# A change to a kernel

A Trainium2 kernel in raw Bass. Each change is traced through the code before it is run; then its result is given, and at the end why.

## The inputs

From the reference program:

~~~python
D_MODEL = 2048
BATCH = 1
SEQ = 512
DEPTH = 1
HEAD_DIM = 64
D_RWKV = 1024
D_FOX = D_MODEL - D_RWKV
H_RWKV = D_RWKV // HEAD_DIM
H_FOX = D_FOX // HEAD_DIM
D_DECAY_LORA = 64
D_AAA_LORA = 64
D_GATE_LORA = 160
D_FF = 4 * D_MODEL
D_PLE = 256
Q_BLOCK = 128
NORM_EPS = 1e-6
GN_EPS = 64e-5
N_SHIFT = 3 * D_RWKV + D_DECAY_LORA + D_AAA_LORA + D_GATE_LORA
D_IN = N_SHIFT + 3 * D_FOX + H_FOX
RWKV_SPLITS = [D_RWKV, 2 * D_RWKV, 3 * D_RWKV, 3 * D_RWKV + D_DECAY_LORA, 3 * D_RWKV + D_DECAY_LORA + D_AAA_LORA]
FOX_SPLITS = [D_FOX, 2 * D_FOX, 3 * D_FOX]
kernel_name = "hybrid_rwkv7_fox_parallel_heads"
_drawn_inputs = setup_inputs
def setup_inputs(seed: int = 0) -> dict:
    key = jax.random.key(seed)
    ks = jax.random.split(key, 32)
    f32 = jnp.float32
    def nrm(k, shape, scale):
        return jax.random.normal(k, shape, f32) * scale
    L = DEPTH
    return {
        "x": nrm(ks[0], (BATCH, SEQ, D_MODEL), 1.0),
        "p": nrm(ks[1], (DEPTH, BATCH, SEQ, D_PLE), 1.0),
        "norm_mix": 1.0 + nrm(ks[2], (L, D_MODEL), 0.02),
        "w_in": nrm(ks[3], (L, D_MODEL, D_IN), D_MODEL ** -0.5),
        "mu_shift": 0.5 + nrm(ks[4], (L, N_SHIFT), 0.1),
        "w0": nrm(ks[5], (L, D_RWKV), 0.5),
        "w2": nrm(ks[6], (L, D_DECAY_LORA, D_RWKV), D_DECAY_LORA ** -0.5),
        "a0": nrm(ks[7], (L, D_RWKV), 0.1),
        "a2": nrm(ks[8], (L, D_AAA_LORA, D_RWKV), D_AAA_LORA ** -0.5),
        "g2": nrm(ks[9], (L, D_GATE_LORA, D_RWKV), D_GATE_LORA ** -0.5),
        "k_k": 0.85 + nrm(ks[10], (L, D_RWKV), 0.02),
        "k_a": 1.0 + nrm(ks[11], (L, D_RWKV), 0.02),
        "r_k": nrm(ks[12], (L, H_RWKV, HEAD_DIM), 0.1),
        "gn_w": 1.0 + nrm(ks[13], (L, D_RWKV), 0.02),
        "gn_b": nrm(ks[14], (L, D_RWKV), 0.02),
        "b_f": 3.0 + nrm(ks[15], (L, H_FOX), 1.0),
        "q_norm": 1.0 + nrm(ks[16], (L, HEAD_DIM), 0.02),
        "k_norm": 1.0 + nrm(ks[17], (L, HEAD_DIM), 0.02),
        "w_out": nrm(ks[18], (L, D_MODEL, D_MODEL), D_MODEL ** -0.5),
        "norm_mlp": 1.0 + nrm(ks[19], (L, D_MODEL), 0.02),
        "w_ff1": nrm(ks[20], (L, D_MODEL, D_FF), D_MODEL ** -0.5),
        "w_ff2": nrm(ks[21], (L, D_FF, D_MODEL), D_FF ** -0.5),
        "norm_ple": 1.0 + nrm(ks[22], (L, D_MODEL), 0.02),
        "w_ple_gate": nrm(ks[23], (L, D_MODEL, D_MODEL), D_MODEL ** -0.5),
        "w_ple_proj": nrm(ks[24], (L, D_PLE, D_MODEL), D_PLE ** -0.5),
        "norm_final": 1.0 + nrm(ks[25], (D_MODEL,), 0.02),
    }
def setup_inputs(seed=0):
    import zlib
    import numpy as np
    out = dict(_drawn_inputs(seed))
    spreads = {}
    factors = {'norm_mix': 3.358,
     'a0': 2.994,
     'k_k': 200.0,
     'k_a': 5.58,
     'gn_w': 58.112,
     'gn_b': 62.768,
     'q_norm': 32.492,
     'k_norm': 37.654,
     'norm_mlp': 11.604,
     'norm_ple': 200.0,
     'norm_final': 20.369,
     'p': 8.0,
     'w_ple_gate': 8.0,
     'w_ple_proj': 8.0}
    for name, (base, spread) in spreads.items():
        noise = np.random.default_rng([zlib.crc32(name.encode()), seed]).standard_normal(out[name].shape)
        drawn = base * np.exp(spread * noise) if base else spread * noise
        out[name] = __import__('jax').numpy.asarray(drawn.astype(out[name].dtype))
    for name, factor in factors.items():
        out[name] = (out[name] * factor).astype(out[name].dtype)
    return out
~~~

## The kernel

This version passes the check below. Parts that the changes do not touch are left out, as marked.

~~~python
import numpy as np
from contextlib import ExitStack
import concourse.bass as bass
from concourse import mybir
F32 = mybir.dt.float32
F32R = mybir.dt.float32r
ALU = mybir.AluOpType
ACT = mybir.ActivationFunctionType
AX = mybir.AxisListType
P = 128
D = 2048
T = 512
KT = D // P
HD = 64
DR = 1024
NPAIR = DR // P
# ... lines 17 to 19 left out
C = 64
NC = T // C
# ... lines 22 to 24 left out
UK = KT // 2
NEG = -1e30
# ... lines 27 to 35 stand in the diff
    c = np.zeros((P, C_COLS), np.float32)
    p = np.arange(P)
    j = p % C
    t = np.arange(C)
    c[:, C_ID:C_ID + P] = np.eye(P)
    c[:, C_ONE:C_ONE + P] = 1.0
    c[:, C_MASK:C_MASK + C] = t[None, :] > j[:, None]
    c[:, C_MASK + C:C_MASK + 2 * C] = t[None, :] >= j[:, None]
    for n in range(6):
        b = 1 << n
        c[:, C_LVL + n * C:C_LVL + (n + 1) * C] = (
            (j[:, None] // (2 * b) == t[None, :] // (2 * b)) & (j[:, None] % (2 * b) < b) & (t[None, :] % (2 * b) >= b))
    c[:, C_BLK:C_BLK + P] = (p[:, None] // HD == p[None, :] // HD) / HD
    c[:, C_HEAD:C_HEAD + 2] = p[:, None] // HD == np.arange(2)[None, :]
    c[:, C_EYE2:C_EYE2 + C] = t[None, :] == j[:, None]
    c[:, C_LVT:C_LVT + C] = (j[:, None] == t[None, :] + 1) & (j[:, None] % 2 == 1)
# ... lines 52 to 56 left out
def build(nc, x, p, norm_mix, w_in, mu_shift, w0, w2, a0, a2, g2, k_k, k_a, r_k, gn_w, gn_b, b_f, q_norm,
# ... lines 58 to 60 left out
    def sg(name):
        if name not in sems:
            sems[name] = ctx.enter_context(nc.semaphore(name))
        return sems[name]
    def sb(name, shape, where, dt=F32):
        n = 4
        for s in shape[1:]:
            n *= s
        t = nc.alloc_sbuf_tensor_at(name, shape, dt, offset=where[0])
        where[0] += (n + 63) // 64 * 64
        return t
# ... lines 72 to 79 left out
    h_end = top[0]
# ... lines 81 to 91 left out
    def const(c, n, parts=slice(0, P)):
        return cst[parts, c:c + n]
    ident, ones, eye2 = const(C_ID, P), const(C_ONE, P), const(C_EYE2, C)
    head_of = const(C_HEAD, 2)
    acc = [nc.alloc_psum_tensor(f"acc{i}", [P, T], F32) for i in range(2)]
    bank = [nc.alloc_psum_tensor(f"bank{i}", [P, T], F32) for i in range(6)]
    def dram(name, shape):
        return nc.dram_tensor(name, shape, F32, kind="Internal").ap()
# ... lines 100 to 102 left out
    ab_d = dram("ab_d", (P, NC, 4, NPAIR, C))
    v_d = dram("v_d", (NC, P, NPAIR, C))
# ... lines 105 to 125 left out
    at = [arena]
    xin = sb("xin", [P, 4, T // P, P], at)
    prow = sb("prow", [P, 2, P], at)
    at = [arena]
# ... lines 130 to 170 left out
    at = [once_at]
# ... lines 172 to 176 left out
    f2 = sb("f2", [16, T], at)
    f3 = sb("f3", [16, T], at)
# ... lines 179 to 196 stand in the diff
    assert at[0] <= arena
    at = [arena]
    st = sb("st", [P, 2, NPAIR, C], at)
    after_state = at[0]
    y_all = sb("y_all", [P, NPAIR, T], at)
    yb = sb("yb", [P, NPAIR, T], at)
    g2a = sb("g2a", [P, DR], at)
    g2b = sb("g2b", [32, DR], at)
    after_y = at[0]
# ... lines 206 to 212 stand in the diff
    def low(b):
        return m3(b[:, 0:H * C], H)
    def by_time(t):
        return t.rearrange("p (h j) t -> p j h t", h=2)
    keep = [h_end - 3 * 2048 - 256 - 2048]
# ... lines 218 to 220 left out
    ec = sb("ec", [P, NPAIR, NC], keep)
    assert side_end <= h_end - 3 * 2048 - 256 - 2048, side_end - h_end
    assert keep[0] <= h_end and at[0] <= h_end - 3 * 2048 - 256 - 2048, (at[0], h_end)
    at = [arena]
    spread4 = sb("spread4", [8, 4, P], at)
    assert at[0] <= after_state
# ... lines 227 to 232 stand in the diff
    at = [(nc.sbuf_base + 63) // 64 * 64]
    p_in = sb("p_in", [P, T // P, DPLE], at)
# ... lines 235 to 247 left out
    assert top[0] <= nc.sbuf_usable_end, (top[0], nc.sbuf_usable_end)
# ... lines 249 to 254 left out
    with nc.Block() as block:
        @block.sync
        def _(sp):
            def unit(slot, src, n):
                sp.wait_ge(sg("w_split"), n + 1)
                sp.dma_start(w_raw[:, slot, :, :], src).then_inc(sg(f"w_landed{slot}"), 16)
# ... lines 261 to 266 left out
            sp.dma_start(cst[:, :], consts[:, 0:C_RESET]).then_inc(sg("constants_landed"), 16)
# ... lines 268 to 294 left out
            def load_pair(i):
                sp.wait_ge(sg("ev_free0"), i * 48 + 80)
                sp.sem_inc(sg("sp_waits_taken"), 1)
                sp.wait_ge(sg("ev_free1"), i * 48 + 64)
                sp.sem_inc(sg("sp_waits_taken"), 1)
                sp.wait_ge(sg("side_inputs_used"), i + 1)
                for t, dst in enumerate((kin, rin, vin, qin, k_in)):
                    dst = dst[:, 1:] if t < 3 else dst[:, :]
                    sp.dma_start(dst, z_d[bass.ds(i * Z_PAIR + (2 + t), 1), :, :].rearrange("a p t -> (a p) t")).then_inc(sg("side_landed"), 16)
# ... lines 304 to 306 left out
                for k in range(2):
                    sp.dma_start(ncb[:, k, :], c_d[bass.ds(i * 2 + k, 1), :].broadcast_to([P, T])).then_inc(sg("side_landed"), 16)
# ... lines 309 to 317 left out
            for dst, src in ((xin_wa[:, 1:], z_d[0]), (xin_g[:, 1:], z_d[1]), (xin_h[:, 1:], zo_d[0:32, :]),
# ... lines 319 to 321 left out
                sp.dma_start(dst, src).then_inc(sg("once_landed"), 16)
# ... lines 323 to 333 left out
            load_pair(NPAIR - 1)
            load_fox_v(NPAIR - 1)
# ... lines 336 to 354 stand in the diff
            for k in range(4):
                if k == 2:
# ... lines 357 to 361 left out
            with sp.Fori(0, FG) as g:
                for view, m0, row, cc in ((ff1_v, 0, 0, D), (ff2_v, KT, KT, 0)):
                    with sp.Fori(0, KT // 2) as i:
                        for b in range(2):
                            for s in range(2):
                                r0 = s * UK
                                src = (view[:, r0:r0 + UK, bass.ds(g * D + i * (2 * P) + b * P, P)] if cc else
# ... lines 369 to 394 left out
        def _(pe):
            pe.sem_inc(sg("unit_done"), 2)
# ... lines 397 to 403 stand in the diff
                    pe.wait_ge(sg("w_split"), n + s + 3)
                    for k in range(UK):
# ... lines 406 to 409 left out
                        mm(dst, wh, hi[:, kt, :], start=kt == 0, stop=False)
                        mm(dst, wh, lo[:, kt, :], start=False, stop=False)
                        last = mm(dst, wl, hi[:, kt, :], start=False, stop=kt == KT - 1)
# ... lines 413 to 423 left out
            def spread_sumsq(n):
                pe.wait_ge(sg("squares_summed"), 2 + KT * (n + 1))
                mm(bank[3][:, :], ones, sumsq[:, :], start=True, stop=True).then_inc(sg("sumsq_spread"), 1)
            pe.wait_ge(sg("constants_landed"), 16)
            pe.wait_ge(sg("gain_landed"), 16)
            mm(bank[0][:, 0:16], prow[0:16, 0, :], ident[0:16, 0:16], start=True, stop=True).then_inc(sg("gain_transposed"), 1)
# ... lines 430 to 454 left out
            def logits(i, k):
                ph = slice(k * HD, (k + 1) * HD)
# ... lines 457 to 464 left out
            def weigh_values(i, k):
                ph = slice(k * HD, (k + 1) * HD)
# ... lines 467 to 470 left out
            def side(i, at):
                if at == 2:
# ... lines 473 to 476 left out
                    mm(bank[1][:, :], wa_in[64:128, :], tx[64:128, :], start=True, stop=True).then_inc(sg("lora_multiplied"), 1)
# ... lines 478 to 500 left out
                if at == 7:
                    pe.wait_ge(sg("rk_ready"), i + 1)
                    mm(bank[1][:, :], const(C_BLK, P), t2[:, :], start=True, stop=True).then_inc(sg("bonus_summed"), 1)
# ... lines 504 to 518 left out
            for at in (2, 3, 4, 5, 7, 7.5, 8, 10.5, 11.5):
# ... lines 520 to 611 stand in the diff
                        pe.wait_ge(sg("y_scaled"), NB * (i - 1) + n + 1)
                    mm(bank[n][:, :], const(C_BLK, P), y_all[:, NB * i + n, :], start=True, stop=True).then_inc(sg("mean_done"), 1)
                def gate(n):
                    if i:
                        pe.wait_ge(sg("y_finished"), NB * (i - 1) + n + 1)
                    else:
                        pe.wait_ge(sg("sa_ready"), 2 * NC)
                    f = slice((NB * i + n) * P, (NB * i + n + 1) * P)
                    mm(gate_banks[n][:, :], g2a[:, f], sga[:, :], start=True, stop=False)
                    mm(gate_banks[n][:, :], g2b[:, f], sgb[:, :], start=False, stop=True).then_inc(sg("gates_done"), 1)
# ... lines 622 to 636 left out
                for n in range(NB):
                    mm(bank[n][:, :], spread4[:, n, :], hrt[:, :], start=True, stop=True).then_inc(sg("head_spread"), 1)
# ... lines 639 to 655 left out
            def embed(i, b):
# ... lines 657 to 659 left out
                for k in range(2):
                    mm(bank[b][:, :], pw_hi[:, b, k, :], p_hi[:, k, :], start=k == 0, stop=False)
                    mm(bank[b][:, :], pw_hi[:, b, k, :], p_lo[:, k, :], start=False, stop=False)
                    last = mm(bank[b][:, :], pw_lo[:, b, k, :], p_hi[:, k, :], start=False, stop=k == 1)
# ... lines 664 to 667 left out
            with pe.Fori(0, KT // 4) as i:
                for b in range(4):
# ... lines 670 to 672 left out
                        last = nc.tensor.transpose(bank[2 + b][:, q * P:(q + 1) * P], hn[:, b, q * P:(q + 1) * P], ident)
# ... lines 674 to 680 stand in the diff
            act.sem_inc(sg("out_ready"), 4)
            for b in range(4):
                act.sem_inc(sg(f"out_stored{b}"), 16)
            A = nc.scalar.activation
            def settled():
                act.sem_inc(sg("act_waits_taken"), 1)
            def hi_unit(s, i, m, outer=0, a_turn=2):
                act.wait_ge(sg(f"w_landed{s}"), i * (16 * a_turn) + outer * 16 + 16 * (m + 3))
                act.wait_ge(sg("unit_done"), i * (2 * a_turn) + outer * 2 + (Z_ODD + 2 * m + s + 1))
                A(w_hi[:, s, :, :], w_raw[:, s, :, :], ACT.Copy).then_inc(sg("w_hi_ready"), 1)
# ... lines 691 to 695 left out
            def fold(hi, gain, f, n, b, gains=True):
                act.wait_ge(sg("h_ready"), n + 1)
                if gains:
                    A(hi[:, bass.ds(f, 1), :], h[:, bass.ds(f, 1), :], ACT.Copy, scale=pc(gain, f)).then_inc(sg("operand_hi_ready"), 1)
# ... lines 700 to 706 left out
            A(par[:, 0:16], bank[0][:, 0:16], ACT.Copy).then_inc(sg("gain_ready"), 1)
# ... lines 708 to 711 left out
            for s in range(2):
                act.wait_ge(sg(f"w_landed{s}"), 32)
                act.wait_ge(sg("unit_done"), s + 1)
                A(w_hi[:, s, :, 0:48], w_raw[:, s, :, 0:48], ACT.Copy).then_inc(sg("w_hi_ready"), 1)
# ... lines 716 to 718 left out
            A(par[:, 16:], bank[4][:, 16:160], ACT.Copy).then_inc(sg("parameters_ready"), 1)
# ... lines 720 to 769 left out
            def side(i, at):
                if at == 1:
                    act.wait_ge(sg("side_landed"), i * 144 + 144)
                    for k, src in enumerate((qin, k_in)):
                        A(sq[:, k, :], src[:, :], ACT.Square).then_inc(sg("qk_squares_ready"), 1)
# ... lines 775 to 781 left out
                if at == 3:
                    act.wait_ge(sg("head_rows_done"), i + 1)
                    A(hrt[0:6, :], bank[5][0:6, :], ACT.Copy).then_inc(sg("head_rows_ready"), 1)
# ... lines 785 to 788 left out
                if at == 4:
                    act.wait_ge(sg("exps_ready"), i * 3 + 1)
                    settled()
                    A(ec[:, bass.ds(i, 1), :], e_in[:, :].rearrange("p (a c t) -> p a c t", a=1, c=NC)[:, :, :, C - 1], ACT.Copy).then_inc(sg("ends_ready"), 1)
                if at == 5:
                    act.wait_ge(sg("fv_done"), i + 1)
                    A(vtm[:, :, :], bank[0][:, :].rearrange("p (q n) -> p q n", q=4), ACT.Copy).then_inc(sg("fv_ready"), 1)
# ... lines 796 to 800 left out
                if at == 8:
                    act.wait_ge(sg("features_made"), i + 1)
                    act.dma_start(ab_d[:, :, :, bass.ds(i, 1), :].rearrange("p c k a t -> p (c k) (a t)"), ab[:, :, :, :].rearrange("p c k t -> p (c k) t")).then_inc(sg("features_stored"), 16)
                    act.dma_start(v_d[:, :, bass.ds(i, 1), :].rearrange("c p a t -> p c (a t)"), vs[:, :].rearrange("p (c t) -> p c t", c=NC)).then_inc(sg("features_stored"), 16)
# ... lines 805 to 810 left out
                if at == 12:
                    act.wait_ge(sg("heads_done"), i * 2 + 2)
                    act.wait_ge(sg("fox_stored"), i * 16 + 16)
                    A(og[:, :], bank[1][:, :], ACT.Copy).then_inc(sg("fox_taken"), 1)
# ... lines 815 to 817 left out
            with act.Fori(0, NPAIR - 1) as i:
# ... lines 819 to 848 stand in the diff
                    A(squares[n], y_all[:, NB * i + n, :], ACT.Square).then_inc(sg("y_squares_ready"), 1)
# ... lines 850 to 852 left out
                A(hrt[:, :], bank[5][0:8, :], ACT.Copy).then_inc(sg("head_rows_ready"), 1)
                if i == 0:
                    act.wait_ge(sg("output_landed"), 16 * 11)
                for n in range(NB):
                    A(a_hi[:, NPAIR + NB * i + n, :], yf[:, NB * i + n, :], ACT.Copy).then_inc(sg("operand_hi_ready"), 1)
                    act.wait_ge(sg("y_scaled"), NB * i + n + 1)
                    y = y_all[:, NB * i + n, :]
                    A(y, y, ACT.Identity, bias=pc("gn_b", NB * i + n), scale=pc("gn_w", NB * i + n)).then_inc(sg("y_affine"), 1)
                    for k in {0: (), NB - 1: (NB - 2, NB - 1)}.get(n, (n - 1,)):
                        act.wait_ge(sg("y_finished"), NB * i + k + 1)
                        A(a_hi[:, NB * i + k, :], y_all[:, NB * i + k, :], ACT.Copy).then_inc(sg("operand_hi_ready"), 1)
            stage(M_OUT, KT, body=lambda i, b: fold(b_hi, "norm_mlp", 2 * i + b, 2 * i + (b + KT), b))
            def hidden(g):
                def body(i, b):
                    act.wait_ge(sg("relu_squared"), 2 * i + g * KT + (b + 1))
                    settled()
                    A(a_hi[:, bass.ds(2 * i + b, 1), :], sq[:, b:b + 1, :], ACT.Copy).then_inc(sg("operand_hi_ready"), 1)
# ... lines 870 to 878 left out
            def prepare():
                root(2)
                act.wait_ge(sg("p_transposed"), 1)
                for k in range(2):
                    A(p_t[:, k, :], bank[k][:, :], ACT.Copy).then_inc(sg("p_taken"), 1)
                act.wait_ge(sg("p_taken"), 2)
                A(p_hi[:, :, :], p_t[:, :, :], ACT.Copy).then_inc(sg("p_hi_ready"), 1)
# ... lines 886 to 917 left out
        def _(dve):
# ... lines 919 to 922 left out
            chain = [0, 0, 0]
# ... lines 924 to 1048 left out
            def side(i, at):
# ... lines 1050 to 1054 left out
                if at == 2:
# ... lines 1056 to 1058 left out
                    V.tensor_scalar(means[:, :, 2:6], sums[:, :, 2:6], 1.0 / HD, EPS, ALU.mult, ALU.add).then_inc(sg("head_means_ready"), 1)
# ... lines 1060 to 1092 left out
                if at == 8:
# ... lines 1094 to 1096 left out
                    dve.sem_inc(sg("side_inputs_used"), 1)
# ... lines 1098 to 1100 left out
                pair_tiles(i, 2 + Z_PAIR, side)
            unchained(NPAIR - 1, end)
# ... lines 1103 to 1162 stand in the diff
                    dve.wait_ge(sg("mean_done"), NB * i + n + 1)
                    V.tensor_tensor(y, y, bank[n][:, :], ALU.subtract).then_inc(sg("y_centred"), 1)
                dve.wait_ge(sg("head_sums_done"), NPAIR + i + 1)
                V.tensor_scalar(hs[:, :], bank[5][:, 0:32], 1.0 / HD, GN_EPS, ALU.mult, ALU.add).then_inc(sg("head_means_ready"), 1)
                dve.wait_ge(sg("head_roots_ready"), NPAIR + i + 1)
                V.reciprocal(hr[:, :], hr[:, :]).then_inc(sg("head_inverse_ready"), 1)
                def finish(k):
                    y = y_all[:, NB * i + k, :]
                    dve.wait_ge(sg("y_affine"), NB * i + k + 1)
                    then(V.tensor_tensor(y, y, yb[:, NB * i + k, :], ALU.add))
                    dve.wait_ge(sg("gates_done"), NB * i + k + 1)
                    V.tensor_tensor(y, y, gate_banks[k][:, :], ALU.mult).then_inc(sg("y_finished"), 1)
                def split(k):
                    dve.wait_ge(sg("operand_hi_ready"), KT + 2 * NB * i + min(2 * k + 3, 2 * NB))
                    V.tensor_tensor(a_lo[:, NB * i + k, :], y_all[:, NB * i + k, :], a_hi[:, NB * i + k, :].bitcast(F32),
# ... lines 1178 to 1190 left out
            def grow(i, b):
                V.tensor_tensor(h[:, bass.ds(2 * i + b, 1), :], h[:, bass.ds(2 * i + b, 1), :], acc[b][:, :].rearrange("p (a t) -> p a t", a=1),
                                ALU.add).then_inc(sg("acc_taken"), 1)
            def grown(hi, lo, gain, n_h, n_op, n_acc):
                def body(i, b):
                    grow(i, b)
                    dve.wait_ge(sg("acc_taken"), 2 * i + (n_acc + b + 3))
                    dve.sem_inc(sg("h_ready"), 1)
# ... lines 1199 to 1202 left out
            def hidden(g):
                def body(i, b):
                    V.scalar_tensor_tensor(ev[:, b, :], acc[b][:, :], 0.0, rstd[:, :], ALU.max, ALU.mult).then_inc(sg("acc_taken"), 1)
# ... lines 1206 to 1262 left out
        def _(pool):
            G = nc.gpsimd
            pool.sem_inc(sg("squares_summed"), 2)
            G.memset(prow[:, :, :], 0.0).then_inc(sg("rows_cleared"), 1)
            def sums(n):
                if n:
                    pool.wait_ge(sg("sumsq_spread"), n)
                G.memset(sumsq[:, :], 0.0).then_inc(sg("sumsq_cleared"), 1)
                pool.wait_ge(sg("sumsq_cleared"), n + 1)
                with pool.Fori(0, KT // 2) as i:
                    for b in range(2):
                        pool.wait_ge(sg("squares_ready"), 2 * i + (n * KT + b + 1))
                        G.tensor_tensor(sumsq[:, :], sumsq[:, :], sq[:, b, :], ALU.add).then_inc(sg("squares_summed"), 1)
# ... lines 1276 to 1281 left out
            for b, r in enumerate((slice(0, 32), slice(32, 48))):
# ... lines 1283 to 1285 left out
            for t in (kin, rin, vin, xin_wa, xin_g, xin_h):
                G.memset(t[:, 0:1], 0.0).then_inc(sg("first_columns_zero"), 1)
            with pool.Fori(0, Z_TILES // 2) as i:
                for b in range(2):
                    pool.wait_ge(sg("acc_taken"), 2 * i + (b + 3))
                    pool.dma_start(z_d[bass.ds(2 * i + b, 1), :, :].rearrange("a p t -> (a p) t"), ev[:, b, :]).then_inc(sg(f"ev_free{b}"), 16)
# ... lines 1292 to 1313 stand in the diff
_INS = ["x", "p", "norm_mix", "w_in", "mu_shift", "w0", "w2", "a0", "a2", "g2", "k_k", "k_a", "r_k", "gn_w", "gn_b",
        "b_f", "q_norm", "k_norm", "w_out", "norm_mlp", "w_ff1", "w_ff2", "norm_ple", "w_ple_gate", "w_ple_proj",
        "norm_final"]
def kernel(**inputs):
# ... lines 1318 to 1321 left out
    for name in _INS + ["consts"]:
        a = constants() if name == "consts" else np.ascontiguousarray(inputs[name])
        arrays[f"in_{name}"] = a
        args.append(nc.dram_tensor(f"in_{name}", a.shape, mybir.dt.from_np(a.dtype), kind="ExternalInput").ap())
    args.append(nc.dram_tensor("out", (1, T, D), F32, kind="ExternalOutput").ap())
# ... lines 1327 to 1329 left out
~~~

## The check

Each version is built for the chip and then run in the instruction-level simulator with its race detector on. The run must end, and the outputs must be finite and agree with the reference within bounds. A version can fail by a data race, a semaphore race, a deadlock, NaN or inf, wrong values, a read of memory that it has not written, or a refusal by the build. The simulator fills memory that was never written with NaN and refuses most reads of bytes that still belong to an earlier tile.

## Change 1, to the kernel above

~~~diff
--- before.py
+++ after.py
@@ -27,9 +27,9 @@
 Z_TILES = 50
 Z_PAIR = 6
 Z_COLUMNS = (DR, 0, 2 * DR, N_SHIFT, N_SHIFT + DR, N_SHIFT + 2 * DR)
-C_ID, C_ONE, C_MASK, C_LVL = 0, 128, 256, 384
-C_BLK, C_HEAD, C_CAUS = 768, 896, 898
-C_EYE2, C_LVT, C_RESET = 1026, 1090, 1154
+C_ID, C_ONE, C_MASK, C_LVT, C_LVL = 0, 128, 256, 384, 448
+C_BLK, C_HEAD, C_CAUS = 832, 960, 962
+C_EYE2, C_RESET = 1090, 1154
 C_SPREAD = C_RESET + T
 C_COLS = C_SPREAD + 4 * P
 def constants():
@@ -179,18 +179,14 @@
     bf = sb("bf", [16, 1], at)
     assert at[0] <= side_end
     at = [(nc.sbuf_base + 63) // 64 * 64]
-    x4 = [sb(f"x4{b}", [P, 4, NPAIR, C], at) for b in range(2)]
-    vc = [sb(f"vc{b}", [P, NPAIR, C], at) for b in range(2)]
-    gb = sb("gb", [P, NPAIR, 2, C], at)
-    gk = sb("gk", [P, NPAIR, 2, C], at)
-    nm = sb("nm", [P, 5, NPAIR, C], at)
-    xs = sb("xs", [P, 2, NPAIR, C], at)
-    xt = sb("xt", [P, NPAIR, C], at)
+    NX = 3
+    x4 = [sb(f"x4{b}", [P, 4, NPAIR, C], at) for b in range(NX)]
+    vc = [sb(f"vc{b}", [P, NPAIR, C], at) for b in range(NX)]
+    gb = sb("gb", [P, 2, NPAIR, 2, C], at)
+    gk = sb("gk", [P, 2, NPAIR, 2, C], at)
+    xx = sb("xx", [P, 3, NPAIR, C], at)
+    xf = sb("xf", [P, NPAIR, C], at)
     qt = sb("qt", [P, NPAIR, C], at)
-    bt = sb("bt", [P, NPAIR, C], at)
-    ktm = sb("ktm", [P, NPAIR, C], at)
-    vt = sb("vt", [P, NPAIR, C], at)
-    r2 = sb("r2", [P, NPAIR, C], at)
     rr = sb("rr", [P, NPAIR, C], at)
     sa = sb("sa", [P, NPAIR, C], at)
     sn = sb("sn", [P, NPAIR, C], at)
@@ -206,7 +202,7 @@
     assert at[0] <= h_end, at[0] - h_end
     H = NPAIR // 2
     pairs = [slice(g * H, (g + 1) * H) for g in range(2)]
-    gram, wide, side_by, whole = bank[0:2], bank[2:4], acc, bank[4:6]
+    p_b, x_b, t_b, w_b = bank[0:2], bank[2:4], acc, bank[4:6]
     heads = (slice(0, HD), slice(HD, P))
     def m3(b, n=NPAIR):
         return b.rearrange("p (n t) -> p n t", n=n)
@@ -227,6 +223,9 @@
     at = [after_y]
     yf = sb("yf", [P, NPAIR, T], at)
     assert at[0] <= arena_h
+    nm = sb("nm", [P, 5, NPAIR, C], at)
+    tm = sb("tm", [P, 2, 3, NPAIR, C], at)
+    assert at[0] <= h_end - 3 * 2048 - 256 - 2048, (at[0], h_end)
     NB = 4
     gate_banks = [bank[4], acc[0], acc[1], bank[5]]
     squares = [sq[:, 0, :], sq[:, 1, :], ev[:, 0, :], ev[:, 1, :]]
@@ -336,19 +335,19 @@
             sp.wait_ge(sg("features_stored"), 48 * NPAIR + 48)
             sp.wait_ge(sg("unit_done"), 2 + Z_ODD + 2 * Z_TILES)
             def load_chunk(c):
-                sp.dma_start(x4[c % 2][:, :, :, :], ab_d[:, c, :, :, :]).then_inc(sg(f"chunk_landed{c % 2}"), 16)
-                sp.dma_start(vc[c % 2][:, :, :], v_d[c]).then_inc(sg(f"chunk_landed{c % 2}"), 16)
-            load_chunk(0)
-            load_chunk(1)
+                sp.dma_start(x4[c % NX][:, :, :, :], ab_d[:, c, :, :, :]).then_inc(sg(f"chunk_landed{c % NX}"), 16)
+                sp.dma_start(vc[c % NX][:, :, :], v_d[c]).then_inc(sg(f"chunk_landed{c % NX}"), 16)
+            for c in range(NX):
+                load_chunk(c)
             sp.wait_ge(sg("fox_stored"), 16 * NPAIR + 16)
             for k in range(4):
                 sp.dma_start(yb[:, 2 * k:2 * k + 2, :], bonus_d[2 * k:2 * k + 2, :, :].rearrange("n p t -> p n t")).then_inc(sg("output_landed"), 16)
             sp.dma_start(g2a[:, :], g2[0, 0:P, :]).then_inc(sg("output_landed"), 16)
             sp.dma_start(g2b[:, :], g2[0, P:P + 32, :]).then_inc(sg("output_landed"), 16)
-            for c in range(2, NC):
-                sp.wait_ge(sg("y_multiplied"), c)
+            for c in range(NX, NC):
+                sp.wait_ge(sg("y_multiplied"), c - NX + 1)
                 load_chunk(c)
-            sp.wait_ge(sg("y_taken"), 2 * NC + 2)
+            sp.wait_ge(sg("y_taken"), 2 * NC)
             sp.dma_start(spread4[:, :, :], consts[0:8, C_SPREAD:C_SPREAD + 4 * P].rearrange("p (s n) -> p s n", s=4)).then_inc(sg("output_landed"), 16)
             for k in range(4):
                 sp.dma_start(yf[:, 2 * k:2 * k + 2, :], fox_d[2 * k:2 * k + 2, :, :].rearrange("n p t -> p n t")).then_inc(sg("output_landed"), 16)
@@ -397,7 +396,6 @@
             pe.sem_inc(sg("x_transposed"), 4)
             pe.sem_inc(sg("ple_done"), 2)
             pe.sem_inc(sg("final_transposed"), 4)
-            pe.sem_inc(sg("y_multiplied"), 1)
             mm = nc.tensor.matmul
             def gemm(dst, hi, lo, n, width=P, ready=None, beside=None):
                 for s in range(2):
@@ -520,92 +518,114 @@
                 side(NPAIR - 1, at)
             pe.wait_ge(sg("state_cleared"), 1)
             pe.wait_ge(sg("fox_taken"), NPAIR + 1)
-            def within(g, dst, lhs, rhs):
+            ROWS, TURNED = 0, 1
+            def within(dst, lhs, rhs, a, b, start=True, stop=True):
                 for j in range(H):
-                    for tp in heads:
-                        last = mm(low(dst)[tp, j, :], lhs(tp, g * H + j), rhs(tp, g * H + j), start=True, stop=True)
+                    for q in range(2):
+                        for g in range(2):
+                            i, o = heads[q ^ (g & a)], heads[q ^ (g & b)]
+                            last = mm(low(dst[g])[o, j, :], lhs(i, g * H + j), rhs(i, g * H + j),
+                                      start=start and (stop or j == 0), stop=stop)
                 return last
-            def to_time(dst, lhs, rhs, n=C):
+            def to_time(dst, lhs, rhs, n=C, at=0, b=ROWS, start=True):
+                for j in range(H):
+                    for q in range(2):
+                        for g, ph in enumerate(heads):
+                            o = heads[q ^ (g & b)]
+                            last = mm(dst[g][o, at + j * n:at + (j + 1) * n], lhs(ph, 2 * j + q), rhs(ph, 2 * j + q),
+                                      start=start, stop=start or j == H - 1)
+                return last
+            def to_features(dst, lhs, rhs, start=False, stop=False):
                 for j in range(H):
                     for q, tp in enumerate(heads):
                         for g, ph in enumerate(heads):
-                            last = mm(dst[g][tp, j * n:(j + 1) * n], lhs(ph, 2 * j + q), rhs(ph, 2 * j + q), start=True, stop=True)
-                return last
-            def to_features(dst, lhs, rhs, start=True):
-                for j in range(H):
-                    for q, tp in enumerate(heads):
-                        for g, ph in enumerate(heads):
-                            last = mm(low(dst[q])[ph, j, :], lhs(tp, g * H + j), rhs(tp, g * H + j), start=start and j == 0, stop=not start and j == H - 1)
+                            last = mm(low(dst[q])[ph, j, :], lhs(tp, g * H + j), rhs(tp, g * H + j), start=start and j == 0, stop=stop and j == H - 1)
                 return last
             def turn(dst, src):
                 for j in range(H):
                     last = nc.tensor.transpose(dst[:, j * P:(j + 1) * P], src[:, 2 * j:2 * j + 2, :].rearrange("p n t -> p (n t)"), ident)
                 last.then_inc(sg("turned"), 1)
-            def chunk(c):
-                x, v = x4[c % 2], vc[c % 2]
-                state = st[:, c % 2, :, :]
-                def wait(name, n, k, g=1):
-                    pe.wait_ge(sg(name), 2 * (c * n + k) - 1 + g)
-                def feature(n):
-                    return n % 2 * H + n // 2
-                pe.wait_ge(sg(f"chunk_landed{c % 2}"), 32 * (c // 2 + 1))
-                to_time(gram, lambda ph, n: x[ph, 2, n, :], lambda ph, n: x[ph, 0:2, n, :], P).then_inc(sg("products_done"), 1)
-                pe.wait_ge(sg("y_taken"), 2 * c + 2)
-                to_time(side_by, lambda ph, n: x[ph, 0, n, :], lambda ph, n: x[ph, 2, n, :]).then_inc(sg("n_turned"), 1)
+            def feature(n):
+                return n % 2 * H + n // 2
+            def products(c):
+                x = x4[c % NX]
+                pe.wait_ge(sg(f"chunk_landed{c % NX}"), 32 * (c // NX + 1))
+                to_time(p_b, lambda ph, n: x[ph, 2, n, :], lambda ph, n: x[ph, 0:2, n, :], P).then_inc(sg("products_done"), 1)
+                to_time(t_b, lambda ph, n: x[ph, 0, n, :], lambda ph, n: x[ph, 2, n, :])
+                to_time(t_b, lambda ph, n: x[ph, 2, n, :], lambda ph, n: x[ph, 0, n, :], at=H * C, b=TURNED).then_inc(sg("begun"), 1)
+                if c > 1:
+                    pe.wait_ge(sg("y_taken"), 2 * c)
+                turn(w_b[0], vc[c % NX][:, :, :])
+                turn(w_b[1], x[:, 2, :, :])
+                if c > 0:
+                    pe.wait_ge(sg("inverse_ready"), 2 * c)
+                to_time(x_b, lambda ph, n: x[ph, 3, n, :], lambda ph, n: x[ph, 0:2, n, :], P).then_inc(sg("products_done"), 1)
+                pe.wait_ge(sg("turns_taken"), 3 * c + 1)
+                turn(w_b[0], x[:, 3, :, :])
+            def first(c, lv):
+                pe.wait_ge(sg("n_ready"), 5 * c + lv)
+                if lv == 1:
+                    pe.wait_ge(sg("begun_ready"), 2 * c + 2)
+                else:
+                    pe.wait_ge(sg("xt_ready"), 2 * (4 * c + lv - 1))
+                within(p_b, lambda i, m: nm[i, lv - 1, m, :], lambda i, m: xx[i, 0, m, :], ROWS, TURNED).then_inc(sg("pt_done"), 1)
+            def second(c, lv):
+                old = 1 + (lv - 1) % 2
+                pe.wait_ge(sg("q_ready"), 2 * (5 * c + lv))
+                if lv == 1:
+                    pe.wait_ge(sg("products_ready"), 4 * c + 4)
+                else:
+                    pe.wait_ge(sg("x_ready"), 2 * (4 * c + lv - 1))
+                if lv < 5:
+                    within(t_b, lambda i, m: xx[i, old, m, :], lambda i, m: qt[i, m, :], TURNED, ROWS).then_inc(sg("xt_done"), 1)
+                within(x_b, lambda i, m: qt[i, m, :], lambda i, m: xx[i, old, m, :], TURNED, TURNED).then_inc(sg("x_done"), 1)
+            def right_side(c):
+                x, state, b = x4[c % NX], st[:, c % 2, :, :], c % 2
+                pe.wait_ge(sg("turns_taken"), 3 * min(c + 2, NC))
+                if c == NC - 1:
+                    pe.wait_ge(sg("y_taken"), 2 * c + 2)
+                within(w_b, lambda i, m: gk[i, b, m, 0, :], lambda i, m: tm[i, b, 0, m, :], ROWS, TURNED, stop=False).then_inc(sg("r2_done"), 1)
                 pe.wait_ge(sg("state_ready"), 2 * c + 2)
-                to_time(wide, lambda ph, n: x[ph, 3, n, :], lambda ph, n: x[ph, 0:2, n, :], P).then_inc(sg("products_done"), 1)
-                turn(whole[0], v[:, :, :])
-                turn(whole[1], x[:, 2, :, :])
+                pe.wait_ge(sg("r2_done"), c + 1)
+                to_time(w_b, lambda ph, n: x[ph, 0, n, :], lambda ph, n: state[ph, feature(n), :], b=TURNED, start=False).then_inc(sg("r_done"), 1)
+            def solve(c):
+                pe.wait_ge(sg("r_ready"), 2 * c + 2)
+                pe.wait_ge(sg("inverse_ready"), 2 * c + 2)
+                within(w_b, lambda i, m: xf[i, m, :], lambda i, m: rr[i, m, :], TURNED, ROWS).then_inc(sg("sa_done"), 1)
+            def new_state(c):
+                b = c % 2
+                pe.wait_ge(sg("sa_ready"), 2 * c + 2)
+                to_features(w_b, lambda tp, m: tm[tp, b, 2, m, :], lambda tp, m: tm[tp, b, 0, m, :], start=True)
+                to_features(w_b, lambda tp, m: tm[tp, b, 1, m, :], lambda tp, m: sa[tp, m, :], stop=True).then_inc(sg("s_done"), 1)
+            def output_of_state(c):
+                x, state = x4[c % NX], st[:, c % 2, :, :]
+                if c < NC - 1:
+                    pe.wait_ge(sg("state_summed"), 2 * c + 2)
+                else:
+                    pe.wait_ge(sg("sa_ready"), 2 * c + 2)
+                for j in range(H):
+                    for q in range(2):
+                        for ph in heads:
+                            last = mm(low(w_b[q])[ph, j, :], state[ph, q * H + j, :], x[ph, 1, 2 * j + q, :], start=j == 0, stop=False)
+                last.then_inc(sg("y1_done"), 1)
+            def output_of_chunk(c):
+                b = c % 2
+                pe.wait_ge(sg("y1_done"), c + 1)
+                to_features(w_b, lambda tp, m: tm[tp, b, 0, m, :], lambda tp, m: gk[tp, b, m, 1, :])
+                to_features(w_b, lambda tp, m: sa[tp, m, :], lambda tp, m: gb[tp, b, m, 1, :], stop=True).then_inc(sg("y_multiplied"), 1)
+            chain = (None, right_side, solve, new_state, output_of_state, output_of_chunk)
+            for c in range(-1, NC):
+                if c < NC - 1:
+                    products(c + 1)
                 for lv in range(1, 6):
-                    old = (lv - 1) % 2
-                    for g in range(2):
-                        wait("n_ready", 5, lv, g)
-                        if lv == 1:
-                            wait("xt0_ready", 1, 1, g)
-                        else:
-                            wait("xt_ready", 4, lv - 1, g)
-                        within(g, gram[g], lambda tp, m: nm[tp, lv - 1, m, :], lambda tp, m: xt[tp, m, :]).then_inc(sg("pt_done"), 1)
-                    if lv == 2:
-                        pe.wait_ge(sg("turns_taken"), 3 * c + 1)
-                        turn(whole[0], x[:, 3, :, :])
-                        pe.wait_ge(sg("turns_taken"), 3 * c + 2)
-                        for m in range(NPAIR):
-                            for tp in heads:
-                                last = mm(m3(whole[1])[tp, m, :], gk[tp, m, 0, :], vt[tp, m, :], start=True, stop=True)
-                        last.then_inc(sg("r2_done"), 1)
-                    if lv == 4:
-                        pe.wait_ge(sg("turns_taken"), 3 * c + 3)
-                        pe.wait_ge(sg("r2_taken"), c + 1)
-                        to_time(whole, lambda ph, n: x[ph, 0, n, :], lambda ph, n: state[ph, feature(n), :]).then_inc(sg("r1_done"), 1)
-                    for g in range(2):
-                        wait("q_ready", 5, lv, g)
-                        if lv == 1:
-                            wait("x0_ready", 1, 1, g)
-                            wait("products_ready", 2, 2, g)
-                        else:
-                            wait("x_ready", 5, lv - 1, g)
-                        if lv < 5:
-                            within(g, side_by[g], lambda tp, m: xs[tp, old, m, :], lambda tp, m: qt[tp, m, :]).then_inc(sg("xt_done"), 1)
-                        within(g, wide[g], lambda tp, m: qt[tp, m, :], lambda tp, m: xs[tp, old, m, :]).then_inc(sg("x_done"), 1)
-                wait("r_ready", 1, 1)
-                for n in range(NPAIR):
-                    for ph in heads:
-                        mm(m3(whole[0])[ph, feature(n), :], state[ph, feature(n), :], x[ph, 1, n, :], start=True, stop=True)
-                for g in range(2):
-                    wait("x_ready", 5, 5, g)
-                    within(g, gram[g], lambda tp, m: xs[tp, 1, m, :], lambda tp, m: rr[tp, m, :]).then_inc(sg("sa_done"), 1)
-                wait("xt_ready", 4, 4)
-                to_features(side_by, lambda tp, m: vt[tp, m, :], lambda tp, m: gk[tp, m, 1, :])
-                if c < NC - 1:
-                    to_features(wide, lambda tp, m: ktm[tp, m, :], lambda tp, m: vt[tp, m, :])
-                    wait("sa_ready", 1, 1)
-                    to_features(wide, lambda tp, m: bt[tp, m, :], lambda tp, m: sa[tp, m, :], start=False).then_inc(sg("s_done"), 1)
-                wait("sa_ready", 1, 1)
-                to_features(side_by, lambda tp, m: sa[tp, m, :], lambda tp, m: gb[tp, m, 1, :], start=False).then_inc(sg("y_multiplied"), 1)
-            for c in range(NC):
-                chunk(c)
+                    if c < NC - 1:
+                        first(c + 1, lv)
+                    if c >= 0 and (lv != 3 or c < NC - 1):
+                        chain[lv](c)
+                    if c < NC - 1:
+                        second(c + 1, lv)
             pe.wait_ge(sg("output_landed"), 16 * 6)
-            pe.wait_ge(sg("y_taken"), 2 * NC + 2)
+            pe.wait_ge(sg("y_taken"), 2 * NC)
             for i in range(NPAIR // NB):
                 for n in range(NB):
                     if i:
@@ -674,7 +694,6 @@
                     last.then_inc(sg("final_transposed"), 1)
         @block.scalar
         def _(act):
-            act.sem_inc(sg("y_taken"), 2)
             act.sem_inc(sg("fox_taken"), 1)
             act.sem_inc(sg("fox_stored"), 16)
             act.sem_inc(sg("features_stored"), 48)
@@ -819,30 +838,39 @@
                 pair_tiles(i, 2 + Z_PAIR, side)
             for at in range(1, 13):
                 side(NPAIR - 1, at)
-            def chunk(c):
-                def wait(name, n, k, g):
-                    act.wait_ge(sg(name), 2 * (c * n + k) - 1 + g)
-                def turned(k):
-                    act.wait_ge(sg("turned"), 3 * c + k + 1)
-                    A(by_time((vt, bt, ktm)[k][:, :, :]), whole[k % 2][:, :].rearrange("p (j h t) -> p j h t", h=2, t=C), ACT.Copy).then_inc(sg("turns_taken"), 1)
-                turned(0)
-                turned(1)
+            def turned(c, k):
+                act.wait_ge(sg("turned"), 3 * c + k + 1)
+                A(by_time(tm[:, c % 2, (0, 1, 2)[k], :, :]), w_b[k % 2][:, :].rearrange("p (j h t) -> p j h t", h=2, t=C), ACT.Copy).then_inc(sg("turns_taken"), 1)
+            def evict(c, lv):
+                if lv < 5:
+                    act.wait_ge(sg("xt_done"), 4 * c + lv)
+                    for g in range(2):
+                        A(xx[:, 0, pairs[g], :], low(t_b[g]), ACT.Copy).then_inc(sg("xt_ready"), 1)
+                act.wait_ge(sg("x_done"), 5 * c + lv)
+                for g in range(2):
+                    if lv < 5:
+                        A(xx[:, 1 + lv % 2, pairs[g], :], low(x_b[g]), ACT.Copy).then_inc(sg("x_ready"), 1)
+                    else:
+                        A(xf[:, pairs[g], :], low(x_b[g]), ACT.Copy).then_inc(sg("inverse_ready"), 1)
+            def take_sa(c):
+                act.wait_ge(sg("sa_done"), c + 1)
+                for g in range(2):
+                    A(sa[:, pairs[g], :], low(w_b[g]), ACT.Copy).then_inc(sg("sa_ready"), 1)
+            def take_y(c):
+                act.wait_ge(sg("y_multiplied"), c + 1)
+                for q in range(2):
+                    A(y_all[:, q::2, c * C:(c + 1) * C], low(w_b[q]), ACT.Copy).then_inc(sg("y_taken"), 1)
+            for c in range(-1, NC):
+                if c < NC - 1:
+                    for k in range(3):
+                        turned(c + 1, k)
                 for lv in range(1, 6):
-                    if lv == 3:
-                        turned(2)
-                        act.wait_ge(sg("r2_done"), c + 1)
-                        A(r2[:, :, :], m3(whole[1][:, :]), ACT.Copy).then_inc(sg("r2_taken"), 1)
-                    for g in range(2):
-                        if lv < 5:
-                            wait("xt_done", 4, lv, g)
-                            A(xt[:, pairs[g], :], low(side_by[g]), ACT.Copy).then_inc(sg("xt_ready"), 1)
-                        wait("x_done", 5, lv, g)
-                        A(xs[:, lv % 2, pairs[g], :], low(wide[g]), ACT.Copy).then_inc(sg("x_ready"), 1)
-                for g in range(2):
-                    wait("sa_done", 1, 1, g)
-                    A(sa[:, pairs[g], :], low(gram[g]), ACT.Copy).then_inc(sg("sa_ready"), 1)
-            for c in range(NC):
-                chunk(c)
+                    if c >= 0 and lv == 2:
+                        take_sa(c)
+                    if c >= 0 and lv == 5:
+                        take_y(c)
+                    if c < NC - 1:
+                        evict(c + 1, lv)
             for i in range(NPAIR // NB):
                 for n in range(NB):
                     act.wait_ge(sg("y_centred"), NB * i + n + 1)
@@ -1103,60 +1131,49 @@
             for at in range(1, 13):
                 side(NPAIR - 1, at)
             dve.sem_inc(sg("state_ready"), 2)
-            def chunk(c):
-                def wait(name, g, n, k):
-                    dve.wait_ge(sg(name), 2 * (c * n + k) - 1 + g)
-                def masked(dst, src, k):
-                    dve.wait_ge(sg("products_done"), 2 * c + k + 1)
-                    for g in range(2):
-                        V.tensor_tensor(dst[:, pairs[g], :, :].rearrange("p n a t -> p n (a t)"), m3(src[g][:, :], H),
-                                        const(C_MASK, P)[:, None, :].broadcast_to([P, H, P]), ALU.mult).then_inc(sg("products_ready"), 1)
-                def ones(g, dst, src):
-                    return V.tensor_tensor(dst, src, eye2[:, None, :].broadcast_to([P, H, C]), ALU.add)
-                def level0(g, dst, src, mask, name):
-                    V.tensor_tensor(dst, src, const(mask, C)[:, None, :].broadcast_to([P, H, C]), ALU.mult).then_inc(sg(name + "_masked"), 1)
-                masked(gb, gram, 0)
-                dve.wait_ge(sg("n_turned"), c + 1)
+            def masked(c, dst, src, k):
+                dve.wait_ge(sg("products_done"), 2 * c + k + 1)
                 for g in range(2):
-                    level0(g, xt[:, pairs[g], :], low(side_by[g]), C_LVT, "xt0")
+                    V.tensor_tensor(dst[:, c % 2, pairs[g], :, :].rearrange("p n a t -> p n (a t)"), m3(src[g][:, :], H),
+                                    const(C_MASK, P)[:, None, :].broadcast_to([P, H, P]), ALU.mult).then_inc(sg("products_ready"), 1)
+            def begin(c):
+                masks = const(C_LVT, 2 * C).rearrange("p (k t) -> p k t", k=2)[:, :, None, :].broadcast_to([P, 2, H, C])
+                dve.wait_ge(sg("begun"), c + 1)
                 for g in range(2):
-                    wait("xt0_masked", g, 1, 1)
-                    ones(g, xt[:, pairs[g], :], xt[:, pairs[g], :]).then_inc(sg("xt0_ready"), 1)
-                masked(gk, wide, 1)
+                    V.tensor_tensor(xx[:, 0:2, pairs[g], :], t_b[g][:, :].rearrange("p (k n t) -> p k n t", k=2, n=H), masks, ALU.mult).then_inc(sg("begun_masked"), 1)
                 for g in range(2):
-                    wait("products_ready", g, 2, 1)
-                    level0(g, xs[:, 0, pairs[g], :], gb[:, pairs[g], 0, :], C_LVL, "x0")
+                    dve.wait_ge(sg("begun_masked"), 2 * c + g + 1)
+                    V.tensor_tensor(xx[:, 0:2, pairs[g], :], xx[:, 0:2, pairs[g], :], eye2[:, None, None, :].broadcast_to([P, 2, H, C]), ALU.add).then_inc(sg("begun_ready"), 1)
+            def add_ones(c, lv):
+                dve.wait_ge(sg("pt_done"), 5 * c + lv)
                 for g in range(2):
-                    wait("x0_masked", g, 1, 1)
-                    ones(g, xs[:, 0, pairs[g], :], xs[:, 0, pairs[g], :]).then_inc(sg("x0_ready"), 1)
-                for lv in range(1, 6):
-                    for g in range(2):
-                        wait("pt_done", g, 5, lv)
-                        ones(g, qt[:, pairs[g], :], low(gram[g])).then_inc(sg("q_ready"), 1)
-                    if lv == 4:
-                        dve.wait_ge(sg("r1_done"), c + 1)
-                        dve.wait_ge(sg("r2_taken"), c + 1)
-                        for g in range(2):
-                            V.tensor_tensor(rr[:, pairs[g], :], low(whole[g]), r2[:, pairs[g], :], ALU.add).then_inc(sg("r_ready"), 1)
-                if c < NC - 1:
-                    dve.wait_ge(sg("s_done"), c + 1)
-                    for q in range(2):
-                        V.tensor_tensor(sn[:, pairs[q], :], st[:, c % 2, pairs[q], :], low(wide[q]), ALU.add).then_inc(sg("state_summed"), 1)
-                    for q in range(2):
-                        wait("state_summed", q, 1, 1)
-                        V.tensor_tensor(st[:, (c + 1) % 2, pairs[q], :], sn[:, pairs[q], :], ec[:, q::2, c:c + 1].broadcast_to([P, H, C]),
-                                        ALU.mult).then_inc(sg("state_ready"), 1)
-                dve.wait_ge(sg("y_multiplied"), c + 2)
+                    V.tensor_tensor(qt[:, pairs[g], :], low(p_b[g]), eye2[:, None, :].broadcast_to([P, H, C]), ALU.add).then_inc(sg("q_ready"), 1)
+            def take_right_side(c):
+                dve.wait_ge(sg("r_done"), c + 1)
+                for g in range(2):
+                    V.tensor_copy(rr[:, pairs[g], :], low(w_b[g])).then_inc(sg("r_ready"), 1)
+            def take_state(c):
+                dve.wait_ge(sg("s_done"), c + 1)
                 for q in range(2):
-                    V.tensor_copy(y_all[:, q::2, c * C:(c + 1) * C], m3(whole[0][:, :])[:, pairs[q], :]).then_inc(sg("y_part"), 1)
+                    V.tensor_tensor(sn[:, pairs[q], :], st[:, c % 2, pairs[q], :], low(w_b[q]), ALU.add).then_inc(sg("state_summed"), 1)
                 for q in range(2):
-                    wait("y_part", q, 1, 1)
-                    y = y_all[:, q::2, c * C:(c + 1) * C]
-                    V.tensor_tensor(y, y, low(side_by[q]), ALU.add).then_inc(sg("y_taken"), 1)
+                    dve.wait_ge(sg("state_summed"), 2 * c + q + 1)
+                    V.tensor_tensor(st[:, (c + 1) % 2, pairs[q], :], sn[:, pairs[q], :], ec[:, q::2, c:c + 1].broadcast_to([P, H, C]),
+                                    ALU.mult).then_inc(sg("state_ready"), 1)
             dve.wait_ge(sg("state_cleared"), 1)
             dve.wait_ge(sg("fox_stored"), 16 * NPAIR + 16)
-            for c in range(NC):
-                chunk(c)
+            for c in range(-1, NC):
+                if c < NC - 1:
+                    masked(c + 1, gb, p_b, 0)
+                    begin(c + 1)
+                    masked(c + 1, gk, x_b, 1)
+                for lv in range(1, 6):
+                    if c < NC - 1:
+                        add_ones(c + 1, lv)
+                    if c >= 0 and lv == 1:
+                        take_right_side(c)
+                    if 0 <= c < NC - 1 and lv == 3:
+                        take_state(c)
             for i in range(NPAIR // NB):
                 for n in range(NB):
                     y = y_all[:, NB * i + n, :]
@@ -1292,22 +1309,18 @@
             pool.wait_ge(sg("unit_done"), 2 + Z_ODD + 2 * Z_TILES)
             pool.wait_ge(sg("features_made"), NPAIR)
             G.memset(st[:, 0, :, :], 0.0).then_inc(sg("state_cleared"), 1)
-            def chunk(c):
+            for c in range(NC):
+                pool.wait_ge(sg("products_ready"), 4 * c + 2)
                 for lv in range(1, 6):
-                    for g in range(2):
-                        if lv == 1:
-                            pool.wait_ge(sg("products_ready"), 4 * c + 1 + g)
-                        G.tensor_tensor(nm[:, lv - 1, pairs[g], :], gb[:, pairs[g], 0, :],
-                                        const(C_LVL + lv * C, C)[:, None, :].broadcast_to([P, H, C]), ALU.mult).then_inc(sg("n_ready"), 1)
-            for c in range(NC):
-                chunk(c)
+                    G.tensor_tensor(nm[:, lv - 1, :, :], gb[:, c % 2, :, 0, :], const(C_LVL + lv * C, C)[:, None, :].broadcast_to([P, NPAIR, C]),
+                                    ALU.mult).then_inc(sg("n_ready"), 1)
             for i in range(NPAIR // NB):
                 for n in range(NB):
                     k = NB * i + n
                     pool.wait_ge(sg("operand_hi_ready"), KT + 2 * NB * i + max(2 * n, 1))
                     G.tensor_tensor(a_lo[:, NPAIR + k, :], yf[:, k, :], a_hi[:, NPAIR + k, :].bitcast(F32), ALU.subtract).then_inc(sg("operand_split"), 1)
             pool.wait_ge(sg("operand_split"), 2 * KT)
-            pool.wait_ge(sg("n_ready"), 10 * NC)
+            pool.wait_ge(sg("n_ready"), 5 * NC)
             for n in (1, 2, 3):
                 sums(n)
     ctx.close()
~~~

### Trace

1. Hunks in order.
 - Constants: `C_LVT` moves to 384, `C_LVL` to 448, `C_BLK` to 832, `C_HEAD` to 960, `C_CAUS` to 962, `C_EYE2` to 1090.
 - SBUF: `x4` and `vc` get 3 slots. `gb` and `gk` are doubled. `xx`, `xf`, `tm` are new, `nm` moves, and `xs`, `xt`, `bt`, `ktm`, `vt`, `r2` go.
 - PSUM aliases become `p_b`, `x_b`, `t_b`, `w_b`.
 - SP: loads run three deep; the `y_taken` end wait goes from `2 * NC + 2` to `2 * NC`.
 - PE: `pe.sem_inc(sg("y_multiplied"), 1)` is removed; the chunk body becomes a two-chunk pipeline.
 - ACT: `act.sem_inc(sg("y_taken"), 2)` is removed; ACT now takes turns, levels, `sa` and `y`.
 - DVE: masks, ones, `rr` and state remain. Pool: `n_ready` counts 5 per chunk.

2. Constants. The mask spans 256..384, LVT 384..448, LVL 448..832 (6 x 64), BLK 832..960, HEAD 960..962, CAUS 962..1090, EYE2 1090..1154, RESET 1154. Nothing overlaps, and `const(C_LVT, 2 * C)` covers LVT followed by level 0 of LVL, matching the k order of `xx[:, 0:2]`.

3. Space. The low region removes x4 16384, vc 4096, gb 4096, gk 4096, nm 10240, xs 4096, xt 2048 and four tiles of 2048, which is 53248. It adds 24576 + 6144 + 8192 + 8192 + 6144 + 2048 = 55296, a growth of 2048 bytes. `nm` and `tm` add 22528 bytes after `yf`. The bases are in omitted lines, so neither total can be formed; printed asserts guard them.

4. Are the new PSUM accumulations legal? In `within(..., stop=False)`, `start` is set only at j == 0, for each half `o` of bank `w_b[g]`. The Trainium skill's PSUM page says a start clears the bits of the whole bank over the quadrants written, so j = 1..3 overwrite clear columns and the later `start=False` matmuls add. The change of row tile onto the same bank and quadrants is separated by `pe.wait_ge(sg("r2_done"), c + 1)`, and in the output by `y1_done`. These waits are satisfied by preceding PE instructions.

5. Prologue, c = -1. PE runs `products(0)`: `chunk_landed0` at 32, then p_b, t_b, and with c = 0 neither the `y_taken` nor the `inverse_ready` wait is met. Two turns follow, then x_b, then `turns_taken >= 1` from ACT's `turned(0, 0)`, then the third turn. DVE runs `masked`, `begin`, `masked`: `products_ready` reaches 4 and `begun_ready` 2. Pool waits `products_ready` 2 and raises `n_ready` 1..5. `first(0,1)` needs `n_ready` 1 and `begun_ready` 2; `second(0,1)` needs `q_ready` 2 and `products_ready` 4. Levels 2..5 follow with `xt_ready` 2..8 and `x_ready` 2..8; `inverse_ready` reaches 2. This trip completes.

6. Trip c = 0. `products(1)` skips `y_taken` because c = 1 is not above 1, and waits `inverse_ready >= 2`, which is present. Could p_b be overwritten while DVE reads it? `second(0,5)` already waited `q_ready >= 10`, after the last read. Could t_b? `first(0,5)` waited `xt_ready >= 8`. `right_side(0)` wants `turns_taken >= 3 * min(2, 8)` = 6, supplied by `turned(1, 0..2)`, and `state_ready >= 2`, supplied by `dve.sem_inc`. DVE's `take_right_side(0)` follows `add_ones(1, 1)`, whose matmul was issued earlier. `solve(0)` gets `r_ready` 2; ACT's `take_sa(0)` raises `sa_ready` to 2; `new_state(0)`, `take_state(0)` and `output_of_state(0)` with `state_summed >= 2` proceed. `output_of_chunk(0)` raises `y_multiplied` to 1, and `take_y(0)` at lv 5 needs 1. It raises `y_taken` twice, so `y_taken` = 2.

7. Trip c = 1. PE enters `products(2)`. The slot is 2, with `chunk_landed2` at 32 from the initial loads. p_b and t_b are issued. Then `if c > 1: pe.wait_ge(sg("y_taken"), 2 * c)` asks for 4. What does the semaphore hold? The only printed increments now are those in `take_y`, two per chunk, and the starting `act.sem_inc(sg("y_taken"), 2)` is gone. It holds 2.

8. Can another 2 arrive? They would come from `take_y(1)`, which waits `y_multiplied >= 2`. That value comes from `output_of_chunk(1)`, `chain[5]` of trip c = 1, which PE issues after `products(2)`. PE is stopped inside `products(2)`. ACT in this trip first waits in `turned(2, 0)` for `turned >= 7`, which PE has not reached either: six turns were issued for chunks 0 and 1. The cycle is closed.

9. Could an omitted line raise `y_taken`? The old code had a start of 2, two increments per chunk, and waits `2 * c + 2` and `2 * NC + 2`, which the printed increments meet exactly. The omitted lines are unchanged. A hidden extra increment would have made those old waits pass a chunk early, so none is plausible. The new end waits of `2 * NC` also agree with a start of zero.

10. The remaining use: `right_side` for c = 7 waits `y_taken >= 2 * c + 2` = 16, the total including `take_y(7)`, which depends on that same `right_side`. This is a second cycle, later than the first. Both inner waits are too large by 2 for a start of zero.

11. Other places. Three-slot loads wait `y_multiplied >= c - NX + 1`: load 3 needs 1, which is right with the PE start value removed. `tm` and `gk` alternate by chunk; up to the stop only chunks 0 and 1 have written them. `xf` for chunk 1 is written after `x_done` 10, which follows `solve(0)` on PE. In its chunk loop GpSimd touches only `gb`, `nm` and constants in SBUF. No race appears before the stop.

12. Weighing: the PE wait of 4 against a held value of 2 occurs on every schedule, at the third chunk, and is the first fault met. The unknown space asserts are a lesser risk. The forecast is a hang, with PE in `products(2)`, ACT in `turned(2, 0)`, and DVE and SP behind them.

Verdict before the run: it deadlocks (chance of passing: 3 in 100).

### Result

The version failed with a data race.

~~~text
RaceCondition: Single-core race (core 0)
WRITE(tm_139) without proper synchronization with prior op READ(og_102) that updates fox_stored to 144, but this WRITE only waited on fox_stored >= 128. The prior op is SDMA packets on HWDGE queue of Activation (qActDynamicHW) engines 0,1,2,3,4,5,6,7,8,9,10,11,12,13,14,15 (#32 on engine 0).
Prior Instruction I-7131 : ACT DMACopy wait:S[fox_taken]>=9 out=[dt.float32@fox_d_set+458752:[[512, 128], [1, 512]]] in=[dt.float32@og_102_set:[[512, 128], [1, 512]]] queue=qActDynamicHW mode=Copy oob_is_err=True cce_op=AluOpType.bypass single_packet=False ant_dge_precooked=True  update:S[fox_stored]+=16
Current Instruction I-7133 : ACT Activation wait:S[turned]>=1 out=[dt.float32@tm_139_set:[[3072, 128], [64, 4], [256, 2], [1, 64]]] in=[dt.float32@bank4_set:[[512, 128], [1, 512]], 0, 1, 0] func=ActivationFunctionType.Copy  update:S[turns_taken]++1
~~~

## Trying a fix

The ACT write of `tm` reuses bytes that the last store of `og` may still be reading. `fox_stored` starts at 16 and gains 16 per pair, so all eight stores make 144; ACT had waited only for 128, before `fox_taken` for the last pair. `turned(0, 0)` needs only `turned >= 1`. The old turns wrote tiles in the low region; change 1 put `tm` after `yf`, over `og`. SP and DVE wait for 144, ACT does not. One ACT wait before its chunk loop covers every `tm` slot. Steps 7 to 10 hold as a second fault: with no starting 2, `products(c)` needs chunk c - 2, count `2 * c - 2`, and the last `right_side` needs `2 * c`. Both waits lose 2.

~~~diff
--- before.py
+++ after.py
@@ -555,5 +555,5 @@
                 to_time(t_b, lambda ph, n: x[ph, 2, n, :], lambda ph, n: x[ph, 0, n, :], at=H * C, b=TURNED).then_inc(sg("begun"), 1)
                 if c > 1:
-                    pe.wait_ge(sg("y_taken"), 2 * c)
+                    pe.wait_ge(sg("y_taken"), 2 * c - 2)
                 turn(w_b[0], vc[c % NX][:, :, :])
                 turn(w_b[1], x[:, 2, :, :])
@@ -584,5 +584,5 @@
                 pe.wait_ge(sg("turns_taken"), 3 * min(c + 2, NC))
                 if c == NC - 1:
-                    pe.wait_ge(sg("y_taken"), 2 * c + 2)
+                    pe.wait_ge(sg("y_taken"), 2 * c)
                 within(w_b, lambda i, m: gk[i, b, m, 0, :], lambda i, m: tm[i, b, 0, m, :], ROWS, TURNED, stop=False).then_inc(sg("r2_done"), 1)
                 pe.wait_ge(sg("state_ready"), 2 * c + 2)
@@ -861,4 +861,5 @@
                 for q in range(2):
                     A(y_all[:, q::2, c * C:(c + 1) * C], low(w_b[q]), ACT.Copy).then_inc(sg("y_taken"), 1)
+            act.wait_ge(sg("fox_stored"), 16 * NPAIR + 16)
             for c in range(-1, NC):
                 if c < NC - 1:
~~~

ACT writes `tm` only after all eight stores have read `og`, and their increments do not depend on that write. `products(2)` now asks for 2, supplied by `take_y(0)`, and the last `right_side` asks for 14, supplied by `take_y(6)`. The end waits of 16 still match. The remaining risk is another overlap with a side tile hidden in left-out lines, or an earlier reader of banks 2 to 5 that the old `state_ready` wait covered. The printed order favours a pass. Chance of passing: 77 in 100.

The patched version passed the check.

The run confirms that the added ACT wait ends the reported race and that no further fault shows; the patched version was not run on a chip. The patch cures the fault. It gives up the overlap of the last store of `og` with ACT's turns of chunk 0, and keeps all of the change. Moving `tm` off the bytes of `og` would be another place. Neither the ACT wait nor the two `y_taken` hunks were tested alone.

## Why change 1 failed

The rule is in the message and in the Trainium skill's DMA page: only the full completion increment shows that a DMA is done. PE's wait on `fox_taken` says that `og` was filled, not stored. Before the change the turns' targets `vt`, `bt` and `ktm` stood in the low region. For `y_taken`, a wait may ask only for increments that do not depend on what its own engine issues after it. On a chip nothing orders the pair either, so `fox_d` could receive `tm` bytes; not run.

The trace in hindsight. Step 3 noted that `nm` and `tm` follow `yf`, but only added up bytes and never asked who used them before. Step 5 passed over ACT's `turned(0, 0)` without checking its destination. Its closing "This trip completes" was false: the run stopped in this trip, at that first turn. Step 11 then said "No race appears before the stop", having checked of `tm` only the alternation of its slots, so step 12's ranking was wrong.

The printed cue was the guard on the arena, the region in which `yb`, `yf`, `nm` and `tm` are laid out. SP waits `16 * NPAIR + 16` before loading `yb`, and DVE waits the same before `masked`, which feeds Pool's `nm` through `products_ready`. In the failing version the first write of `tm` has no such wait behind it.

Steps 6 to 8 and 10 found a real fault of arithmetic: 4 asked of `y_taken` when 2 is held, then 16 in `right_side(7)`. The first run stopped before it. The patched version asks `2 * c - 2` and `2 * c`, and runs to the end.

To carry over. When a change moves a tile into space that an earlier phase used, trace its first write back, through the waits on its own engine and on those that it depends on, to the end of every earlier access to that space; for a DMA that is its full completion increment. A wait on the event that filled the old tile, or another engine's wait for the store that no semaphore carries on to that write, does not cover it.
